# A change to a kernel

A Trainium2 kernel in Tile for eight cores. Each change is traced through the code before it is run; then its result is given, and at the end why.

## The inputs

From the reference program:

~~~python
D_MODEL = 1024
BATCH = 1
SEQ = 256
DEPTH = 1
MIX_WIDTH = D_MODEL
HEAD_DIM = 64
ATTN_WIDTH = MIX_WIDTH // 2
N_ATTN_HEADS = ATTN_WIDTH // HEAD_DIM
CONV_WIDTH = MIX_WIDTH - ATTN_WIDTH
CONV_GROUPS = 8
CONV_KERNEL = 31
MOBA_BLOCK = 256
MOBA_TOPK = 3
Q_CHUNK = 32
N_BUCKETS = 32
MAX_DISTANCE = 1024
FFN_HIDDEN = 2816
FFN_CONV = 3
EPS = 1e-6
NEG = -1e30
kernel_name = "hymba_moba_conformer_convffn_adaln"
_drawn_inputs = setup_float32
def setup_float32(seed: int = 0) -> dict:
    key = jax.random.key(0)
    ks = jax.random.split(key, 20)
    D, F = D_MODEL, FFN_HIDDEN
    n_in = 3 * ATTN_WIDTH + 2 * CONV_WIDTH
    nrm = jax.random.normal
    f32 = jnp.float32
    return {
        "x": nrm(ks[0], (BATCH, SEQ, D), f32),
        "c": nrm(ks[1], (BATCH, D), f32),
        "rel_bias": 0.5 * nrm(ks[2], (N_ATTN_HEADS, N_BUCKETS), f32),
        "ada_w": 0.5 * D ** -0.5 * nrm(ks[3], (DEPTH, D, 6 * D), f32),
        "ada_b": 0.02 * nrm(ks[4], (DEPTH, 6 * D), f32),
        "norm1_g": 1.0 + 0.05 * nrm(ks[5], (DEPTH, D), f32),
        "w_in": D ** -0.5 * nrm(ks[6], (DEPTH, D, n_in), f32),
        "q_norm_g": 1.0 + 0.05 * nrm(ks[7], (DEPTH, HEAD_DIM), f32),
        "k_norm_g": 1.0 + 0.05 * nrm(ks[8], (DEPTH, HEAD_DIM), f32),
        "conv_dw_w": CONV_KERNEL ** -0.5 * nrm(ks[9], (DEPTH, CONV_KERNEL, CONV_WIDTH), f32),
        "conv_dw_b": 0.02 * nrm(ks[10], (DEPTH, CONV_WIDTH), f32),
        "conv_norm_g": 1.0 + 0.05 * nrm(ks[11], (DEPTH, CONV_WIDTH), f32),
        "conv_norm_b": 0.02 * nrm(ks[12], (DEPTH, CONV_WIDTH), f32),
        "w_out": MIX_WIDTH ** -0.5 * nrm(ks[13], (DEPTH, MIX_WIDTH, D), f32),
        "norm2_g": 1.0 + 0.05 * nrm(ks[14], (DEPTH, D), f32),
        "w_up": D ** -0.5 * nrm(ks[15], (DEPTH, D, 2 * F), f32),
        "ffn_dw_w": FFN_CONV ** -0.5 * nrm(ks[16], (DEPTH, FFN_CONV, 2 * F), f32),
        "ffn_dw_b": 0.02 * nrm(ks[17], (DEPTH, 2 * F), f32),
        "w_down": F ** -0.5 * nrm(ks[18], (DEPTH, F, D), f32),
    }
def setup_float32(seed=0):
    import zlib
    import numpy as np
    out = dict(_drawn_inputs(seed))
    spreads = {}
    factors = {'rel_bias': 2.933,
     'ada_b': 2.775,
     'norm1_g': 6.585,
     'q_norm_g': 8.0,
     'k_norm_g': 8.0,
     'conv_dw_b': 8.0,
     'conv_norm_g': 7.189,
     'conv_norm_b': 29.733,
     'norm2_g': 3.757,
     'ffn_dw_b': 8.0}
    for name, (base, spread) in spreads.items():
        noise = np.random.default_rng([zlib.crc32(name.encode()), seed]).standard_normal(out[name].shape)
        drawn = base * np.exp(spread * noise) if base else spread * noise
        out[name] = __import__('jax').numpy.asarray(drawn.astype(out[name].dtype))
    for name, factor in factors.items():
        out[name] = (out[name] * factor).astype(out[name].dtype)
    return out
def setup_inputs():
    return {k: jnp.asarray(v).astype(jnp.bfloat16) for k, v in setup_float32(0).items()}
~~~

## The kernel

This version passes the check below.

~~~python
import numpy as np
import concourse.bass as bass
from concourse import mybir
AF = mybir.ActivationFunctionType
ALU = mybir.AluOpType
AX = mybir.AxisListType
BF = mybir.dt.bfloat16
FH = mybir.dt.float16
F32 = mybir.dt.float32
ALL8 = ("core_a", "core_b", "hbm")
BUCKET_STARTS = [0, 1, 2, 3, 4, 5, 6, 7, 8, 9, 10, 11, 12, 13, 14, 15, 16, 21, 27, 35, 46, 59, 77, 99, 128, 166, 216]
EPS = 1e-6
def input_shard_spec():
    return {
        "c": (None, ALL8),
        "rel_bias": (ALL8, None),
        "ada_w": (None, ALL8, None),
        "conv_dw_w": (None, None, ALL8),
        "conv_dw_b": (None, ALL8),
        "conv_norm_g": (None, ALL8),
        "conv_norm_b": (None, ALL8),
        "w_out": (None, None, ALL8),
        "w_down": (None, None, ALL8),
    }
def _onehot():
    import ml_dtypes
    oh = np.zeros((33, 384), np.float32)
    starts = np.array(BUCKET_STARTS)
    for j in range(384):
        d = j - 127
        oh[int(np.searchsorted(starts, d, side="right")) - 1 if d >= 0 else 32, j] = 1.0
    return oh.astype(ml_dtypes.bfloat16)
def _eye():
    import ml_dtypes
    return np.eye(128, dtype=np.float32).astype(ml_dtypes.bfloat16)
def kernel(tc, ins, outs):
    nc = tc.nc
    out = outs[0]
    V, S, G, T, SP = nc.vector, nc.scalar, nc.gpsimd, nc.tensor, nc.sync
    pid = SP.partition_id()
    oh_dram = nc.inline_tensor(_onehot(), name="t5_onehot")
    rank_dram = nc.inline_tensor(np.repeat(np.eye(8, dtype=np.float32)[:, None, :], 128, axis=1), name="rank_onehot")
    eye_dram = nc.inline_tensor(_eye(), name="eye128")
    ET = mybir.EngineType
    with tc.sbuf_pool(name="sb", bufs=1) as sb, tc.psum_pool(name="ps", bufs=1) as pp, tc.tile_pool(name="dr", bufs=1, space=bass.MemoryType.DRAM) as dr:
        with tc.manual_schedule(engines={ET.PE, ET.Activation, ET.DVE, ET.Pool, ET.SP}):
            body(tc, ins, out, V, S, G, T, SP, pid, sb, pp, dr, oh_dram, rank_dram, eye_dram)
def body(tc, ins, out, V, S, G, T, SP, pid, sb, pp, dr, oh_dram, rank_dram, eye_dram):
    def st(shape, dt, name):
        return sb.tile(shape, dt, name=name)
    def mm(name):
        return pp.tile([128, 512], F32, name=name, tag="mm", bufs=6)
    def sm(name):
        return pp.tile([128, 512], F32, name=name, tag="sm", bufs=2)
    def after(inst, *earlier):
        for e in earlier:
            tc.add_manual_dep(inst.ins, e.ins.name, mybir.DependencyInfo(mybir.DependencyClass.Sync, mybir.DependencyReason.DATA), reason="order")
        return inst
    c_t = st([128, 1], BF, "c_t")
    ada = st([128, 6144], BF, "ada")
    x_t = st([128, 2, 1024], BF, "x_t")
    eyeb = st([128, 128], BF, "eyeb")
    win = st([128, 8, 5, 64], BF, "win")
    stg1 = st([56, 128], BF, "stg1")
    stgA = st([16, 128], BF, "stgA")
    stgB = st([128, 128], BF, "stgB")
    stg3 = st([128, 736], BF, "stg3")
    oh = st([33, 384], BF, "oh")
    relc = st([33, 1], BF, "relc")
    rk = st([128, 8], F32, "rk")
    xo = st([128, 2, 128], BF, "xo")
    wout = st([128, 8, 128], BF, "wout")
    wupf = st([128, 5664], BF, "wup")
    wup = wupf[:, 0:5632].rearrange("p (k j n) -> p k j n", k=8, j=2)
    wdn = st([128, 3, 8, 128], BF, "wdn")
    m1s = st([128, 16], F32, "m1s")
    m1r = st([128, 8, 16], F32, "m1r")
    m2s = st([128, 32], F32, "m2s")
    m2r = st([128, 8, 32], F32, "m2r")
    ys = st([128, 256], BF, "ys")
    yr = st([128, 8, 256], BF, "yr")
    zs = st([128, 256], BF, "zs")
    zr = st([128, 8, 256], BF, "zr")
    qs = st([128, 2], F32, "qs")
    qr = st([128, 8, 2], F32, "qr")
    PT = ((0, 128), (128, 128))
    hr = [[st([128, (8, 8, 6)[i], 128], BF, f"hr{a}{i}") for i in range(3)] for a in range(2)]
    fs = [st([128, 128], BF, f"fs{a}") for a in range(2)]
    fr = [st([128, 8, 128], BF, f"fr{a}") for a in range(2)]
    onef = st([128, 384], FH, "onef")
    V.memset(onef[:], 1.0)
    V.memset(relc[32:33, :], -1e30)
    V.memset(stgA[0:1, 0:64], 0.0)
    V.memset(stgB[:], 0.0)
    V.memset(stg3[:], 0.0)
    SP.dma_start(out=ada[:, 0:1024], in_=ins["ada_w"][0, :, 0:1024])
    S.dma_start(out=c_t[:], in_=ins["c"][0].rearrange("(p o) -> p o", o=1))
    SP.dma_start(out=x_t[:, 0, :], in_=ins["x"][0, 0:128, :])
    SP.dma_start(out=ada[:, 1024:2048], in_=ins["ada_w"][0, :, 1024:2048])
    S.preload_act_table_set("natural_log_exp_and_others")
    S.dma_start(out=stg1[0:48, :], in_=ins["ada_b"][0].rearrange("(r f) -> r f", f=128))
    S.dma_start(out=x_t[:, 1, 0:768], in_=ins["x"][0, 128:256, 0:768])
    SP.dma_start(out=x_t[:, 1, 768:1024], in_=ins["x"][0, 128:256, 768:1024])
    S.dma_start(out=eyeb[:], in_=eye_dram[:])
    wi = ins["w_in"][0].rearrange("(k p) (j n) -> p k j n", p=128, j=5)[:, :, :, bass.ds(pid * 64, 64)]
    SP.dma_start(out=win[:, :, 2, :], in_=wi[:, :, 1, :])
    G.dma_start(out=stg1[48:56, :], in_=ins["norm1_g"][0].rearrange("(r f) -> r f", f=128))
    G.dma_start(out=relc[0:32, :], in_=ins["rel_bias"][0].rearrange("(p o) -> p o", o=1))
    G.dma_start(out=stgA[0:1, 64:128], in_=ins["conv_dw_w"][0, 0:1, :])
    G.dma_start(out=stgA[1:16, :].rearrange("s (two c) -> s two c", two=2), in_=ins["conv_dw_w"][0, 1:31, :].rearrange("(s two) c -> s two c", two=2))
    G.dma_start(out=oh[:], in_=oh_dram[:])
    fpar = st([128, 6, 4], F32, "fpar")
    mhalf = st([128, 2], F32, "mhalf")
    G.memset(fpar[:], 0.0)
    G.memset(mhalf[:], -0.5)
    o64 = st([128, 128], BF, "o64")
    csq = st([128, 256], BF, "csq")
    qk = st([128, 2, 256], FH, "qk")
    keK = st([128, 256], BF, "keK")
    keQ = st([128, 256], BF, "keQ")
    cvb = st([128, 1], FH, "cvb")
    v_t = st([128, 2, 128], BF, "v_t")
    yn = st([128, 2, 128], BF, "yn")
    cw = st([128, 16, 128], FH, "cw")
    bd = st([128, 128], BF, "bd")
    oneb = st([128, 128], BF, "oneb")
    ok1 = st([128, 1], BF, "ok1")
    epst = st([128, 1], F32, "epst")
    ainp = st([128, 288], FH, "ainp")
    V.memset(epst[:], EPS)
    V.memset(oneb[:], 1.0)
    V.memset(o64[:], 1.0 / 64)
    V.memset(csq[0:64, :], 0.0)
    V.memset(qk[64:128, :, :], 0.0)
    V.memset(cvb[0:64, :], 0.0)
    V.memset(v_t[:, :, 64:128], 1.0)
    V.memset(yn[:, :, 64:128], 0.0)
    V.memset(cw[:, :, 0:64], 0.0)
    V.memset(ok1[:], 1.0 / 1024)
    V.memset(keK[64:128, :], 0.0)
    V.memset(keQ[0:64, :], 0.0)
    V.memset(ainp[:, 0:32], 0.0)
    G.memset(wupf[:, 5632:5664], 0.0)
    V.memset(bd[:], 0.0)
    V.memset(bd[0:64, 0:64], 1.0 / 64)
    V.memset(bd[64:128, 64:128], 1.0 / 64)
    def warm(n, w=256, p=None):
        p = mm("warm") if p is None else p
        for _ in range(n):
            T.matmul(p[:, 0:w], lhsT=onef[:, 0:128], rhs=onef[:, 0:w], start=True, stop=True)
    with tc.collective(
        replica_groups=[list(range(8))],
        shared_outs=[m1r[:], m2r[:], yr[:], zr[:], qr[:], *[t[:] for h in hr for t in h], *[t[:] for t in fr]],
        sems=20,
    ) as cc:
        sems = cc.sems
        def send(dst, src, i):
            n = cc.remote_dma_broadcast_einops(dst, src, remote_sem=sems[i], repeat="R p f -> S p R f")
            cc.wait_inc(sems[i], n, acquire=[dst])
        ce = st([128, 1], F32, "ce")
        cs = st([128, 1], FH, "cs")
        S.activation(ce[:], c_t[:], AF.Exp, scale=-1.0)
        V.tensor_scalar(out=ce[:], in0=ce[:], scalar1=1.0, scalar2=None, op0=ALU.add)
        V.reciprocal(ce[:], ce[:])
        V.tensor_tensor(out=cs[:], in0=c_t[:], in1=ce[:], op=ALU.mult)
        par = st([128, 56], F32, "par")
        hpA = st([128, 16], BF, "hpA")
        cenf = st([128, 128], FH, "cenf")
        cen = cenf[:, 64:128]
        G.memset(cenf[:, 0:64], 0.0)
        G.dma_start(out=stgB[0:1, 64:128], in_=ins["q_norm_g"][:])
        G.dma_start(out=stgB[1:2, 0:64], in_=ins["k_norm_g"][:])
        G.dma_start(out=stgB[2:3, 64:128], in_=ins["conv_dw_b"][:])
        G.dma_start(out=stgB[3:4, 64:128], in_=ins["conv_norm_g"][:])
        psm = sm("psm")
        warm(16)
        for i in range(16):
            if i == 8:
                warm(1)
            psml = T.matmul(psm[:, i:i + 1], lhsT=ada[:, i * 128:(i + 1) * 128], rhs=cs[:], start=True, stop=True)
        sq = st([128, 2, 512], BF, "sq")
        sv = st([128, 2, 512], BF, "sv")
        ss = st([128, 2, 3], F32, "ss")
        rxs = st([128, 3], F32, "rxs")
        rx = st([128, 2], F32, "rx")
        dgx = st([128, 2, 128], FH, "dgx")
        def sqa(a, lo, n, c):
            S.activation(sq[:, a, 0:n], x_t[:, a, lo:lo + n], AF.Square, accum_out=ss[:, 0, c:c + 1])
        def sqv(a, lo, n, c):
            return V.scalar_tensor_tensor(out=sv[:, a, 0:n], in0=x_t[:, a, lo:lo + n], scalar=1.0, in1=x_t[:, a, lo:lo + n], op0=ALU.mult, op1=ALU.mult, accum_out=ss[:, 1, c:c + 1])
        sqa(0, 0, 512, 0)
        sqv(0, 512, 512, 0)
        V.tensor_scalar(out=rxs[:, 0:1], in0=ss[:, 1, 0:1], scalar1=1024 * EPS, scalar2=None, op0=ALU.add)
        S.activation(rx[:, 0:1], ss[:, 0, 0:1], AF.Ln, bias=rxs[:, 0:1])
        S.activation(rx[:, 0:1], rx[:, 0:1], AF.Exp, scale=-0.5)
        m1 = V.tensor_copy(m1s[:], psm[:, 0:16])
        send(m1r[:], m1s[:], 0)
        G.dma_start(out=stgB[5:13, :], in_=ins["norm2_g"][0].rearrange("(r f) -> r f", f=128))
        G.dma_start(out=stgB[4:5, 64:128], in_=ins["conv_norm_b"][:])
        sqa(1, 0, 288, 1)
        sqv(1, 288, 480, 1)
        sqa(1, 768, 256, 2)
        V.scalar_tensor_tensor(out=rxs[:, 1:2], in0=ss[:, 0, 1:2], scalar=1024 * EPS, in1=ss[:, 1, 1:2], op0=ALU.add, op1=ALU.add)
        S.activation(rx[:, 1:2], ss[:, 0, 2:3], AF.Ln, bias=rxs[:, 1:2])
        S.activation(rx[:, 1:2], rx[:, 1:2], AF.Exp, scale=-0.5)
        after(SP.dma_start(out=win[:, :, 3, :], in_=wi[:, :, 4, :]), psml)
        SP.dma_start(out=win[:, :, 0, :], in_=wi[:, :, 3, :])
        SP.dma_start(out=win[:, 0:4, 1, :], in_=wi[:, 0:4, 0, :])
        SP.dma_start(out=win[:, 4:8, 1, :], in_=wi[:, 4:8, 0, :])
        SP.dma_start(out=rk[:], in_=rank_dram[bass.ds(pid, 1), :, :].rearrange("o p f -> p (o f)"))
        ps1 = sm("ps1")
        T.matmul(ps1[:, 64:80], lhsT=stgA[:], rhs=eyeb[0:16, 0:16], start=True, stop=True)
        T.matmul(ps1[:, 0:56], lhsT=stg1[:], rhs=eyeb[0:56, 0:56], start=True, stop=True)
        ps4 = mm("ps4")
        T.matmul(ps4[:, 0:384], lhsT=relc[:, 0:1].broadcast_to([33, 128]), rhs=oh[:], start=True, stop=True)
        warm(4)
        def mkdgx(a):
            V.tensor_scalar(out=dgx[:, a, :], in0=eyeb[:], scalar1=rx[:, a:a + 1], scalar2=32.0, op0=ALU.mult, op1=ALU.mult)
        mkdgx(0)
        V.tensor_copy(par[:], ps1[:, 0:56])
        mod = st([128, 48], F32, "mod")
        s1 = st([128, 8], F32, "s1")
        V.tensor_reduce(out=mod[:, 0:16], in_=m1r[:].rearrange("p r c -> p c r"), op=ALU.add, axis=AX.X)
        V.tensor_tensor(out=mod[:, 0:16], in0=mod[:, 0:16], in1=par[:, 0:16], op=ALU.add)
        V.scalar_tensor_tensor(out=s1[:], in0=mod[:, 8:16], scalar=1.0, in1=par[:, 48:56], op0=ALU.add, op1=ALU.mult)
        mkdgx(1)
        for h in range(2):
            V.tensor_scalar(out=cen[h * 64:(h + 1) * 64, :], in0=eyeb[h * 64:(h + 1) * 64, h * 64:(h + 1) * 64], scalar1=-1.0 / 64, scalar2=None, op0=ALU.add)
        V.tensor_copy(hpA[:], ps1[:, 64:80])
        tb = st([128, 384], BF, "tb")
        S.activation(tb[:], ps4[:, 0:384], AF.Copy)
        tdr = dr.tile([128 * 384], BF, name="tdr")
        SP.dma_start(out=tdr[:].rearrange("(p f) -> p f", f=384), in_=tb[:])
        SP.dma_start(out=win[:, :, 4, :], in_=wi[:, :, 2, :])
        G.tensor_tensor(out=cw[:, :, 64:128], in0=cen.rearrange("p (o b) -> p o b", o=1).broadcast_to([128, 16, 64]), in1=hpA[:].rearrange("p (a o) -> p a o", o=1).broadcast_to([128, 16, 64]), op=ALU.mult)
        pst = [mm(f"pst{g}") for g in range(4)]
        KO = (2, 0, 3, 1, 6, 4, 7, 5)
        for a in range(2):
            for k in (2, 3, 0, 1, 6, 7, 4, 5):
                T.matmul(pst[k // 2][:, (k % 2) * 256 + a * 128:(k % 2) * 256 + (a + 1) * 128], lhsT=x_t[:, a, k * 128:(k + 1) * 128], rhs=dgx[:, a, :], start=True, stop=True)
        xn = st([128, 8, 256], FH, "xn")
        for k in KO:
            src = pst[k // 2][:, (k % 2) * 256:(k % 2 + 1) * 256]
            if k // 2 % 2 == 0:
                V.scalar_tensor_tensor(out=xn[:, k, :], in0=src, scalar=s1[:, k:k + 1], in1=mod[:, k:k + 1].broadcast_to([128, 256]), op0=ALU.mult, op1=ALU.add)
            else:
                S.activation(xn[:, k, :], src, AF.Identity, scale=s1[:, k:k + 1], bias=mod[:, k:k + 1])
        SP.dma_start(out=ada[:, 2048:3072], in_=ins["ada_w"][0, :, 2048:3072])
        SP.dma_start(out=ada[:, 3072:4096], in_=ins["ada_w"][0, :, 3072:4096])
        SP.dma_start(out=stg3[0:3, 0:704].rearrange("k (j n) -> k j n", j=2), in_=ins["ffn_dw_w"][0].rearrange("k (j n) -> k j n", j=2)[:, :, bass.ds(pid * 352, 352)])
        SP.dma_start(out=stg3[3:4, 0:704].rearrange("k (j n) -> k j n", j=2), in_=ins["ffn_dw_b"][:].rearrange("k (j n) -> k j n", j=2)[:, :, bass.ds(pid * 352, 352)])
        biasT = st([128, 256], BF, "biasT")
        SP.dma_start(out=biasT[:], in_=tdr[127:127 + 128 * 383].rearrange("(p f) -> p f", f=383)[:, 0:256])
        SP.dma_start(out=ada[:, 4096:6144], in_=ins["ada_w"][0, :, 4096:6144])
        wo = ins["w_out"][0]
        SP.dma_start(out=wout[0:64, :, :].rearrange("p q n -> p (q n)"), in_=wo[0:512, :].rearrange("(p q) n -> p (q n)", q=8))
        SP.dma_start(out=wout[64:128, :, :].rearrange("p q n -> p (q n)"), in_=wo[512:1024, :].rearrange("(p q) n -> p (q n)", q=8))
        wu = ins["w_up"][0].rearrange("(k p) (j n) -> p k j n", p=128, j=2)[:, :, :, bass.ds(pid * 352, 352)]
        SP.dma_start(out=xo[:], in_=ins["x"][0].rearrange("(a p) d -> p a d", p=128)[:, :, bass.ds(pid * 128, 128)])
        SP.dma_start(out=wup[:, :, 1, :], in_=wu[:, :, 1, :])
        psK, psQ = mm("psK"), mm("psQ")
        def proj(ps, lo, ks):
            for k in ks:
                T.matmul(ps[:, 0:256], lhsT=win[:, k, lo:lo + 2, :].rearrange("p a b -> p (a b)"), rhs=xn[:, k, :], start=(k == KO[0]), stop=(k == KO[7]))
        rke = st([128, 256], F32, "rke")
        e1 = st([64, 256], F32, "e1")
        H0, H1 = slice(0, 128), slice(128, 256)
        psS, psT = mm("psS"), mm("psT")
        psC = [mm("psC0"), mm("psC1")]
        hpB = st([128, 13], F32, "hpB")
        ps2 = sm("ps2")
        pm = sm("pm")
        gq = st([128, 1], F32, "gq")
        cbb = st([128, 1], F32, "cbb")
        MI = (128, 128, 96)
        proj(psK, 2, KO[0:4])
        proj(psQ, 0, KO[0:2])
        proj(psK, 2, KO[4:6])
        proj(psQ, 0, KO[2:4])
        proj(psK, 2, KO[6:8])
        proj(psQ, 0, KO[4:6])
        T.matmul(ps2[:, 0:13], lhsT=stgB[:], rhs=eyeb[:, 0:13], start=True, stop=True)
        V.tensor_copy(hpB[:], ps2[:, 0:13])
        S.activation(e1[:], psK[64:128, 0:256], AF.Exp, scale=-1.0)
        S.activation(keK[0:64, :], psK[0:64, 0:256], AF.Square)
        for h in (H0, H1):
            V.tensor_scalar(out=e1[:, h], in0=e1[:, h], scalar1=1e30, scalar2=1.0, op0=ALU.min, op1=ALU.add)
        V.tensor_scalar(out=gq[64:128, :], in0=hpB[64:128, 0:1], scalar1=0.125, scalar2=None, op0=ALU.mult)
        V.tensor_copy(cvb[64:128, :], hpB[64:128, 2:3])
        proj(psQ, 0, KO[6:8])
        T.matmul(pm[:, 0:256], lhsT=bd[:], rhs=keK[:], start=True, stop=False)
        S.activation(keQ[64:128, :], psQ[64:128, 0:256], AF.Square)
        S.activation(e1[:, H0], e1[:, H0], AF.Ln)
        S.activation(e1[:, H0], e1[:, H0], AF.Exp, scale=-1.0)
        V.reciprocal(e1[:, H1], e1[:, H1])
        for a in range(2):
            for k in range(8):
                T.matmul(psC[1][:, 128 + a * 64:128 + (a + 1) * 64], lhsT=xn[:, k, a * 128:(a + 1) * 128], rhs=win[:, k, 4, :], start=(k == 0), stop=(k == 7))
            if a == 0:
                T.matmul(pm[:, 0:256], lhsT=bd[:], rhs=keQ[:], start=False, stop=True)
        def mod2(js):
            for i in js:
                d = 32 + (i if i < 8 else i + 16 if i < 16 else i - 8)
                T.matmul(ps2[:, d:d + 1], lhsT=ada[:, 2048 + i * 128:2048 + (i + 1) * 128], rhs=cs[:], start=True, stop=True)
        S.activation(rke[:], pm[:, 0:256], AF.Ln, bias=epst[:])
        S.activation(rke[:], rke[:], AF.Exp, scale=-0.5)
        S.activation(v_t[:, :, 0:64], psC[1][:, 128:256].rearrange("p (a b) -> p a b", a=2), AF.Copy)
        def gated(t):
            V.tensor_tensor(out=ainp[64:128, 30 + t:158 + t], in0=psQ[0:64, t:t + 128], in1=e1[:, t:t + 128], op=ALU.mult)
            V.tensor_tensor(out=ainp[0:64, 31 + t:159 + t], in0=psQ[0:64, t:t + 128], in1=e1[:, t:t + 128], op=ALU.mult)
        mod2(range(16))
        T.matmul(psS[:, 0:128], lhsT=biasT[:, 0:128], rhs=eyeb[:], start=True, stop=False)
        T.matmul(psS[:, 128:256], lhsT=biasT[:, 128:256], rhs=eyeb[:], start=False, stop=False)
        T.matmul(psS[:, 256:384], lhsT=biasT[:, 0:128], rhs=eyeb[:], start=False, stop=False)
        T.matmul(psT[:, 0:256], lhsT=eyeb[:], rhs=biasT[:, 0:256], start=True, stop=False)
        T.matmul(psT[:, 256:384], lhsT=eyeb[:], rhs=biasT[:, 0:128], start=False, stop=False)
        gated(0)
        V.scalar_tensor_tensor(out=qk[0:64, 0, :], in0=psK[0:64, 0:256], scalar=hpB[0:64, 1:2], in1=rke[0:64, :], op0=ALU.mult, op1=ALU.mult)
        V.scalar_tensor_tensor(out=qk[0:64, 1, :], in0=psQ[64:128, 0:256], scalar=gq[64:128, :], in1=rke[64:128, :], op0=ALU.mult, op1=ALU.mult)
        gated(128)
        def conv(h, js):
            for j in js:
                T.matmul(psC[h][:, 0:128], lhsT=cw[:, j, :], rhs=ainp[:, 2 * j + h * 128:2 * j + h * 128 + 128], start=(j == 0), stop=(j == 15))
        conv(0, range(8))
        T.matmul(ps2[:, 16:17], lhsT=cenf[:], rhs=cvb[:], start=True, stop=True)
        V.tensor_copy(cbb[64:128, :], ps2[64:128, 16:17])
        conv(0, range(8, 12))
        T.matmul(psS[:, 0:128], lhsT=qk[:, 1, 0:128], rhs=qk[:, 0, 0:128], start=False, stop=False)
        T.matmul(psS[:, 128:384], lhsT=qk[:, 1, 128:256], rhs=qk[:, 0, :], start=False, stop=True)
        T.matmul(psT[:, 0:256], lhsT=qk[:, 0, 0:128], rhs=qk[:, 1, :], start=False, stop=False)
        T.matmul(psT[:, 256:384], lhsT=qk[:, 0, 128:256], rhs=qk[:, 1, 128:256], start=False, stop=False)
        conv(0, range(12, 16))
        conv(1, range(8))
        for j in range(2):
            for i in range(3):
                T.matmul(ps2[:, 64 + (j * 3 + i) * 4:64 + (j * 3 + i + 1) * 4], lhsT=stg3[:, j * 352 + i * 128:j * 352 + (i + 1) * 128], rhs=eyeb[:, 0:4], start=True, stop=True)
        mod2(range(16, 24))
        nm = st([128, 2], F32, "nm")
        dn = st([128, 2, 128], BF, "dn")
        cz = st([128, 256], F32, "cz")
        zc = st([128, 256], F32, "zc")
        pv = sm("pv")
        pT = st([128, 384], BF, "pT")
        rv = st([128, 2], F32, "rv")
        rvh = st([128, 2], FH, "rvh")
        V.tensor_reduce(out=nm[:, 0:1], in_=psS[:, 0:128], op=ALU.max, axis=AX.X, negate=True)
        S.activation(dn[:, 0, :], eyeb[:], AF.Copy, scale=nm[:, 0:1])
        V.tensor_reduce(out=nm[:, 1:2], in_=psS[:, 128:384], op=ALU.max, axis=AX.X, negate=True)
        V.tensor_scalar(out=dn[:, 1, :], in0=eyeb[:], scalar1=nm[:, 1:2], scalar2=None, op0=ALU.mult)
        S.activation(csq[64:128, H0], psC[0][64:128, 0:128], AF.Square, bias=cbb[64:128, :])
        T.matmul(psT[:, 0:256], lhsT=oneb[:], rhs=dn[:].rearrange("p a b -> p (a b)"), start=False, stop=False)
        T.matmul(psT[:, 256:384], lhsT=oneb[:], rhs=dn[:, 1, :], start=False, stop=True)
        mod2(range(24, 32))
        T.matmul(pv[:, 0:1], lhsT=csq[:, H0], rhs=o64[:, 0:1], start=True, stop=True)
        conv(1, range(8, 16))
        pte = S.activation(pT[:], psT[:, 0:384], AF.Exp)
        S.preload_act_table_set("silu_and_others")
        gjunk = st([128, 4, 8], F32, "gjunk")
        gpar = st([128, 4], F32, "gpar")
        for c, (src, lo, add) in enumerate(((par, 16, 0.0), (par, 32, 1.0), (par, 40, 0.0), (hpB, 5, 0.0))):
            gj = V.scalar_tensor_tensor(out=gjunk[:, c, :], in0=src[:, lo:lo + 8], scalar=add, in1=rk[:], op0=ALU.add, op1=ALU.mult, accum_out=gpar[:, c:c + 1])
        V.tensor_scalar(out=zc[64:128, H0], in0=psC[0][64:128, 0:128], scalar1=cbb[64:128, :], scalar2=None, op0=ALU.add)
        m2c = V.tensor_copy(m2s[:], ps2[:, 32:64])
        send(m2r[:], m2s[:], 3)
        after(SP.dma_start(out=wup[:, 0:3, 0, :], in_=wu[:, 0:3, 0, :]), m2c)
        SP.dma_start(out=wup[:, 3:5, 0, :], in_=wu[:, 3:5, 0, :])
        def rvar(h, src):
            V.tensor_scalar(out=rv[:, h:h + 1], in0=src, scalar1=EPS, scalar2=None, op0=ALU.add)
            G.tensor_tensor(out=rvh[:, h:h + 1], in0=rv[:, h:h + 1], in1=mhalf[:, 0:1], op=ALU.pow)
        def rmul(h):
            T.matmul(pv[:, 128 + h * 128:256 + h * 128], lhsT=rvh[:, h:h + 1].broadcast_to([128, 128]), rhs=eyeb[:], start=True, stop=True)
        rvar(0, pv[:, 0:1])
        for i in range(3):
            V.tensor_copy(fpar[0:MI[i], i:6:3, :], ps2[0:MI[i], 64:88].rearrange("p (j c) -> p j c", c=4)[:, i:6:3, :])
        fdg = st([128, 6, 3, 128], BF, "fdg")
        def mkfdg(j):
            G.tensor_tensor(out=fdg[:, j, :, :], in0=eyeb[:].rearrange("p (o b) -> p o b", o=1).broadcast_to([128, 3, 128]), in1=fpar[:, j, 0:3].rearrange("p (a o) -> p a o", o=1).broadcast_to([128, 3, 128]), op=ALU.mult)
        V.tensor_scalar(out=zc[64:128, H1], in0=psC[1][64:128, 0:128], scalar1=cbb[64:128, :], scalar2=None, op0=ALU.add)
        psY, psL = mm("psY"), mm("psL")
        T.matmul(psY[:, 0:65], lhsT=pT[:, 0:128], rhs=v_t[:, 0, 0:65], start=True, stop=True)
        T.matmul(psY[:, 65:130], lhsT=pT[:, 128:256], rhs=v_t[:, 0, 0:65], start=True, stop=False)
        T.matmul(psY[:, 65:130], lhsT=pT[:, 256:384], rhs=v_t[:, 1, 0:65], start=False, stop=True)
        rmul(0)
        warm(2)
        rl = st([128, 2], F32, "rl")
        V.reciprocal(rl[:], psY[:, 0:130].rearrange("p (a c) -> p a c", a=2)[:, :, 64])
        V.tensor_tensor(out=csq[64:128, H1], in0=zc[64:128, H1], in1=zc[64:128, H1], op=ALU.mult)
        psx = mm("psx")
        T.matmul(psx[:, 256:257], lhsT=csq[:, H1], rhs=o64[:, 0:1], start=True, stop=True)
        V.tensor_tensor(out=yn[:, :, 0:64], in0=psY[:, 0:130].rearrange("p (a c) -> p a c", a=2)[:, :, 0:64], in1=rl[:].rearrange("p (a o) -> p a o", o=1).broadcast_to([128, 2, 64]), op=ALU.mult)
        V.tensor_tensor(out=cz[64:128, H0], in0=pv[64:128, 128:256], in1=zc[64:128, H0], op=ALU.mult)
        msh = st([128, 8], F32, "msh")
        sh2 = st([128, 8], FH, "sh2")
        for a in range(2):
            T.matmul(psL[:, a * 128:(a + 1) * 128], lhsT=yn[:, a, :], rhs=eyeb[:], start=True, stop=True)
        rvar(1, psx[:, 256:257])
        for a in range(2):
            T.matmul(psx[:, a * 128:(a + 1) * 128], lhsT=xo[:, a, :], rhs=eyeb[:], start=True, stop=True)
        psB = sm("psB")
        nB = st([128, 6], F32, "nB")
        G.memset(nB[:], 0.0)
        def shift(j, ks=range(8)):
            for k in ks:
                for i in (range(3) if k < 7 else (2, 1, 0)):
                    m = MI[i]
                    T.matmul(psB[0:m, j * 3 + i:j * 3 + i + 1], lhsT=wup[:, k, j, i * 128:i * 128 + m], rhs=sh2[:, k:k + 1], start=(k == 0 and i == 0), stop=(k == 7 and i == 0))
        warm(3)
        rmul(1)
        def ysend(half, lo, n, i):
            rows = slice(half * 64, half * 64 + 64)
            k = cc.remote_dma_broadcast_einops(yr[rows, :, lo:lo + n], ys[rows, lo:lo + n], remote_sem=sems[i], repeat="R (p q) f -> S (R p) q f", sizes={"q": 8})
            cc.wait_inc(sems[i], k, acquire=[yr[rows, :, lo:lo + n]])
        silu0 = S.activation(ys[64:128, 0:96], cz[64:128, 0:96], AF.Silu, scale=hpB[64:128, 3:4], bias=hpB[64:128, 4:5])
        ysend(1, 0, 96, 2)
        xoT = st([128, 256], F32, "xoT")
        S.activation(xoT[:], psx[:, 0:256], AF.Copy)
        V.tensor_copy(ys[0:64, :], psL[0:64, 0:256])
        V.tensor_reduce(out=msh[:], in_=m2r[:, :, 24:32].rearrange("p r c -> p c r"), op=ALU.add, axis=AX.X)
        ysend(0, 0, 96, 1)
        ysend(0, 96, 160, 18)
        V.tensor_tensor(out=sh2[:], in0=msh[:], in1=par[:, 24:32], op=ALU.add)
        shift(1, range(8))
        shift(0, range(2))
        V.tensor_tensor(out=cz[64:128, H1], in0=pv[64:128, 256:384], in1=zc[64:128, H1], op=ALU.mult)
        V.tensor_reduce(out=mod[:, 16:40], in_=m2r[:, :, 0:24].rearrange("p r c -> p c r"), op=ALU.add, axis=AX.X)
        gown = st([128, 3], F32, "gown")
        gacc = st([128, 3], F32, "gacc")
        gs = st([128, 1], F32, "gs")
        def pick(c):
            V.scalar_tensor_tensor(out=gjunk[:, c, :], in0=mod[:, 16 + c * 8:24 + c * 8], scalar=1.0, in1=rk[:], op0=ALU.mult, op1=ALU.mult, accum_out=gacc[:, c:c + 1])
        pick(0)
        pick(1)
        for lo, n, i in ((96, 96, 14), (192, 64, 19)):
            sil = S.activation(ys[64:128, lo:lo + n], cz[64:128, lo:lo + n], AF.Silu, scale=hpB[64:128, 3:4], bias=hpB[64:128, 4:5])
            ysend(1, lo, n, i)
            if lo == 96:
                after(SP.dma_start(out=wup[:, 5:7, 0, :], in_=wu[:, 5:7, 0, :]), sil)
                SP.dma_start(out=wup[:, 7:8, 0, :], in_=wu[:, 7:8, 0, :])
        mkfdg(4)
        V.scalar_tensor_tensor(out=gown[:, 1:2], in0=gacc[:, 1:2], scalar=gpar[:, 1:2], in1=gpar[:, 3:4], op0=ALU.add, op1=ALU.mult)
        V.tensor_tensor(out=gown[:, 0:1], in0=gacc[:, 0:1], in1=gpar[:, 0:1], op=ALU.add)
        pick(2)
        xs = st([128, 256], F32, "xs")
        V.tensor_scalar(out=xs[:, 0:64], in0=psx[:, 0:64], scalar1=gown[:, 1:2], scalar2=None, op0=ALU.mult)
        V.tensor_tensor(out=gs[:], in0=gown[:, 0:1], in1=gown[:, 1:2], op=ALU.mult)
        V.tensor_tensor(out=gown[:, 2:3], in0=gacc[:, 2:3], in1=gpar[:, 2:3], op=ALU.add)
        S.activation(xs[:, 64:256], psx[:, 64:256], AF.Copy, scale=gown[:, 1:2])
        dg2 = st([128, 128], FH, "dg2")
        g2r = st([128, 128], F32, "g2r")
        x2T = st([128, 2, 128], FH, "x2T")
        def zsend(lo, n, i):
            send(zr[:, :, lo:lo + n], zs[:, lo:lo + n], i)
        OC = ((0, 64), (64, 32), (96, 96), (192, 64))
        psO = [None] * 4
        x2f = st([128, 256], F32, "x2f")
        for c, (lo, n) in enumerate(OC):
            psO[c] = mm(f"psO{c}")
            for r in range(8):
                T.matmul(psO[c][:, 0:n], lhsT=wout[:, r, :], rhs=yr[:, r, lo:lo + n], start=(r == 0), stop=(r == 7))
            if c == 1:
                shift(0, range(2, 5))
                V.scalar_tensor_tensor(out=zs[:, 0:64], in0=psO[0][:, 0:64], scalar=gs[:], in1=xs[:, 0:64], op0=ALU.mult, op1=ALU.add)
                zsend(0, 64, 4)
                V.tensor_scalar(out=dg2[:], in0=eyeb[:], scalar1=gown[:, 2:3], scalar2=None, op0=ALU.mult)
        def zstep(c, lo, n):
            o = lo - OC[c][0]
            V.scalar_tensor_tensor(out=zs[:, lo:lo + n], in0=psO[c][:, o:o + n], scalar=gs[:], in1=xs[:, lo:lo + n], op0=ALU.mult, op1=ALU.add)
        def xstep(c):
            lo, n = OC[c]
            V.scalar_tensor_tensor(out=x2f[:, lo:lo + n], in0=psO[c][:, 0:n], scalar=gown[:, 0:1], in1=xoT[:, lo:lo + n], op0=ALU.mult, op1=ALU.add)
        mkfdg(5)
        mkfdg(3)
        zstep(1, 64, 32)
        for c in range(4):
            xstep(c)
        zstep(2, 96, 32)
        zsend(64, 64, 10)
        zstep(2, 128, 64)
        zstep(3, 192, 64)
        x2h = st([128, 256], FH, "x2h")
        sq2 = st([128, 256], BF, "sq2")
        for lo, n in ((0, 192), (192, 64)):
            S.activation(sq2[:, lo:lo + n], x2f[:, lo:lo + n], AF.Square)
        pg = mm("pg")
        T.matmul(pg[:, 0:128], lhsT=onef[:, 0:128], rhs=dg2[:], start=True, stop=True)
        S.activation(g2r[:], pg[:, 0:128], AF.Copy)
        shift(0, range(5, 8))
        rbc = st([128, 256], F32, "rbc")
        hid = [[st([128, PT[a][1]], BF, f"hid{a}{i}") for i in range(3)] for a in range(2)]
        sg = [[st([128, PT[a][1]], BF, f"sg{a}{i}") for i in range(3)] for a in range(2)]
        psU, pd = {}, {}
        G3, U3 = [(1, i) for i in range(3)], [(0, i) for i in range(3)]
        order = [U3[0], G3[0], U3[1], G3[1], U3[2], G3[2]]
        ut = [[st([128, PT[a][1]], F32, f"ut{a}{i}") for i in range(6)] for a in range(2)]
        uw = [[st([128, 2, PT[a][1]], F32, f"uw{a}{i}") for i in range(6)] for a in range(2)]
        def pu(a, j, i):
            if (a, i) not in psU:
                psU[a, i] = mm(f"pu{a}{i}")
            return psU[a, i][:, j * 128:(j + 1) * 128]
        def up(a, j, i, lo=None, n=None, ks=range(8)):
            if lo is None:
                lo, n = (PT[a], (64, 64))[a == 0]
            o = lo - PT[a][0]
            p = pu(a, j, i)
            for k in ks:
                w0 = k * 704 + j * 352 + i * 128
                T.matmul(p[:, o:o + n], lhsT=wupf[:, w0:w0 + 128], rhs=zr[:, k, lo:lo + n], start=(k == 0), stop=(k == 7))
        def scale2(a, i):
            m = MI[i]
            lo, n = PT[a]
            V.tensor_tensor(out=hb[0:m, i:6:3, 2 + lo:2 + lo + n], in0=psU[a, i][0:m, 0:256].rearrange("p (j n) -> p j n", j=2), in1=rbc[0:m, lo:lo + n].rearrange("p (o n) -> p o n", o=1).broadcast_to([m, 2, n]), op=ALU.mult)
        def scale(a, j, i):
            m, jj = MI[i], j * 3 + i
            lo, n = PT[a]
            V.tensor_tensor(out=hb[0:m, jj, 2 + lo:2 + lo + n], in0=pu(a, j, i)[0:m, 0:n], in1=rbc[0:m, lo:lo + n], op=ALU.mult)
        pcs = {}
        def conv(a, j, i):
            m, jj = MI[i], j * 3 + i
            lo, n = PT[a]
            pc = pcs[a, j, i] = (mm, sm)[j](f"pc{a}{jj}")
            for k in range(3):
                T.matmul(pc[:, 0:n], lhsT=fdg[0:m, jj, k, :], rhs=hb[0:m, jj, k + lo:k + lo + n], start=(k == 0), stop=(k == 2))
        def silu(a, i):
            m, jj = MI[i], 3 + i
            src = pcs[a, 1, i][0:m, 0:PT[a][1]] if (a, 1, i) in pcs else ut[a][jj][0:m, :]
            S.activation(sg[a][i][0:m, :], src, AF.Silu, bias=bp[0:m, jj:jj + 1])
        def fuse(a, i):
            m = MI[i]
            V.scalar_tensor_tensor(out=hid[a][i][0:m, :], in0=pcs[a, 0, i][0:m, 0:PT[a][1]], scalar=bp[0:m, i:i + 1], in1=sg[a][i][0:m, :], op0=ALU.add, op1=ALU.mult)
        def tap(a, i, k):
            m = MI[i % 3]
            lo, n = PT[a]
            dst = ut[a][i][0:m, :] if k == 2 else uw[a][i][0:m, k, :]
            S.activation(dst, hb[0:m, i, k + lo:k + lo + n], AF.Identity, scale=fpar[0:m, i, k:k + 1], **({"bias": bp[0:m, i:i + 1]} if k == 2 and i < 3 else {}))
        def stt(a, i, k):
            m = MI[i % 3]
            lo, n = PT[a]
            t = ut[a][i][0:m, :]
            V.scalar_tensor_tensor(out=t, in0=hb[0:m, i, k + lo:k + lo + n], scalar=fpar[0:m, i, k:k + 1], in1=t, op0=ALU.mult, op1=ALU.add)
        def ptap(a, i, k):
            m = MI[i % 3]
            lo, n = PT[a]
            G.tensor_scalar(out=uw[a][i][0:m, k, :], in0=hb[0:m, i, k + lo:k + lo + n], scalar1=fpar[0:m, i, k:k + 1], scalar2=None, op0=ALU.mult)
        def tadd(a, i, k):
            m = MI[i % 3]
            V.tensor_tensor(out=ut[a][i][0:m, :], in0=ut[a][i][0:m, :], in1=uw[a][i][0:m, k, :], op=ALU.add)
        def tsum(a, i, k):
            m = MI[i % 3]
            G.tensor_tensor(out=ut[a][i][0:m, :], in0=ut[a][i][0:m, :], in1=uw[a][i][0:m, k, :], op=ALU.add)
        def gate(a, i):
            m = MI[i]
            V.tensor_tensor(out=hid[a][i][0:m, :], in0=ut[a][i][0:m, :], in1=sg[a][i][0:m, :], op=ALU.mult)
        def ship(a, i):
            s = (6, 7, 8, 9, 11, 12)[a * 3 + i]
            n = cc.remote_dma_broadcast_einops(hr[a][i][:], hid[a][i][0:MI[i], :], remote_sem=sems[s], repeat="R (p q) f -> S (R p) q f", sizes={"p": 16})
            cc.wait_inc(sems[s], n, acquire=[hr[a][i][:]])
        dn_seen = [0, 0]
        def down(a, i, lo=0, hi=8):
            rs = range(lo, min(hi, (8, 8, 6)[i]))
            parts = ((0, 128),) if a == 0 else ((0, 64), (64, 64))
            for c, n in parts:
                if (a, c) not in pd:
                    pd[a, c] = mm(f"pd{a}{c}")
                for x, r in enumerate(rs):
                    T.matmul(pd[a, c][:, 0:n], lhsT=hr[a][i][:, r, :], rhs=wdn[:, i, r, c:c + n], start=(dn_seen[a] + x == 0), stop=(dn_seen[a] + x == 21))
            dn_seen[a] += len(rs)
        for j, i in order[:3]:
            up(0, j, i, 0, 64)
        psr = sm("psr")
        for a in range(2):
            T.matmul(psr[:, a:a + 1], lhsT=sq2[:, a * 128:(a + 1) * 128], rhs=ok1[:], start=True, stop=True)
        for j, i in order[3:]:
            up(0, j, i, 0, 64)
        qsl = V.tensor_scalar(out=qs[:], in0=psr[:, 0:2], scalar1=EPS / 8, scalar2=None, op0=ALU.add)
        send(qr[:], qs[:], 5)
        zsend(128, 128, 13)
        mkfdg(2)
        V.tensor_copy(x2h[:], x2f[:])
        for i in range(3):
            q = (8, 8, 6)[i]
            ld = SP.dma_start(out=wdn[:, i, 0:q, :].rearrange("p q n -> p (q n)"), in_=ins["w_down"][0].rearrange("(r h) n -> r h n", h=352)[:, i * 128:i * 128 + q * 16, :].rearrange("r (p q) n -> r p (q n)", q=q))
            if i == 0:
                after(ld, qsl)
        for i in range(3):
            V.tensor_scalar(out=nB[0:MI[i], i:6:3], in0=psB[0:MI[i], i:6:3], scalar1=-1.0, scalar2=None, op0=ALU.mult)
        hb = st([128, 6, 258], BF, "hb")
        for h in range(2):
            V.tensor_copy(hb[:, :, h], nB[:])
        wsum = st([128, 6], F32, "wsum")
        bp = st([128, 6], F32, "bp")
        V.tensor_reduce(out=wsum[:], in_=fpar[:, :, 0:3], op=ALU.add, axis=AX.X)
        r2 = st([128, 2], F32, "r2")
        r2r = V.tensor_reduce(out=r2[:], in_=qr[:].rearrange("p r c -> p c r"), op=ALU.add, axis=AX.X)
        V.tensor_tensor(out=bp[:], in0=wsum[:], in1=nB[:], op=ALU.mult)
        V.tensor_tensor(out=bp[:], in0=fpar[:, :, 3], in1=bp[:], op=ALU.subtract)
        r2h = st([128, 2], FH, "r2h")
        for a in range(2):
            G.tensor_tensor(out=r2h[:, a:a + 1], in0=r2[:, a:a + 1], in1=mhalf[:, a:a + 1], op=ALU.pow)
        for j, i in order[2:4] + order[:2]:
            up(0, j, i, 64, 64)
        pq = [sm("pq0"), sm("pq1")]
        def bcast(a):
            T.matmul(pq[a][:, 0:128], lhsT=r2h[:, a:a + 1].broadcast_to([128, 128]), rhs=eyeb[:], start=True, stop=True)
            S.activation(rbc[:, a * 128:(a + 1) * 128], pq[a][:, 0:128], AF.Copy)
        def resid():
            px = pcs["px"] = sm("px")
            for a in range(2):
                T.matmul(px[:, a * 128:(a + 1) * 128], lhsT=x2h[:, a * 128:(a + 1) * 128], rhs=eyeb[:], start=True, stop=True)
        def resid2():
            S.activation(x2T[:], pcs["px"][:, 0:256].rearrange("p (a b) -> p a b", a=2), AF.Copy)
        bcast(0)
        plan = (
            (up, 1, 1, 0), (scale2, 0, 1), (scale2, 0, 0), (bcast, 1), (tap, 0, 1, 2), (up, 1, 0, 0),
            (tap, 0, 0, 1), (conv, 0, 1, 1), (tap, 0, 0, 2), (scale, 1, 1, 0), (stt, 0, 1, 1), (scale, 1, 0, 0),
            (ptap, 0, 0, 0), (up, 0, 1, 2), (silu, 0, 1), (tsum, 0, 0, 1), (stt, 0, 1, 0), (up, 0, 0, 2),
            (tsum, 0, 0, 0), (conv, 0, 1, 0), (tap, 1, 0, 2), (scale2, 0, 2), (silu, 0, 0), (up, 1, 1, 1),
            (gate, 0, 1), (conv, 1, 1, 0), (up, 1, 0, 1), (silu, 1, 0), (conv, 0, 1, 2), (silu, 0, 2),
            (stt, 1, 0, 1), (gate, 0, 0), (stt, 1, 0, 0), (conv, 0, 0, 2), (scale, 1, 0, 1), (gate, 1, 0),
            (fuse, 0, 2), (up, 1, 0, 2), (scale, 1, 1, 1), (ship, 0, 1), (up, 1, 1, 2), (tap, 1, 1, 2),
            (stt, 1, 1, 1), (conv, 1, 1, 1), (down, 0, 1, 0, 4), (down, 0, 1, 4, 8), (silu, 1, 1), (scale, 1, 1, 2),
            (stt, 1, 1, 0), (ship, 0, 0), (scale, 1, 0, 2), (ship, 0, 2), (gate, 1, 1), (conv, 1, 1, 2),
            (resid,), (conv, 1, 0, 2), (down, 0, 2, 3, 6), (down, 0, 0, 0, 4), (silu, 1, 2), (ship, 1, 0),
            (down, 0, 0, 4, 8), (down, 0, 2, 0, 3), (down, 1, 0, 4, 8), (down, 1, 0, 0, 4), (ship, 1, 1), (down, 1, 1, 4, 8),
            (fuse, 1, 2), (ship, 1, 2), (resid2,), (down, 1, 1, 0, 4), (down, 1, 2, 0, 8),
        )
        for f, *args in plan:
            f(*args)
        fm = [st([128, 128], FH, f"fm{a}") for a in range(2)]
        def fmul(a, c, n):
            V.tensor_tensor(out=fm[a][:, c:c + n], in0=pd[a, c][:, 0:n], in1=g2r[:, c:c + n], op=ALU.mult)
        def fadd(a, c, n, i):
            r = V.tensor_tensor(out=fs[a][:, c:c + n], in0=fm[a][:, c:c + n], in1=x2T[:, a, c:c + n], op=ALU.add)
            send(fr[a][:, :, c:c + n], fs[a][:, c:c + n], i)
            return r
        fmul(0, 0, 128)
        fadd(0, 0, 128, 15)
        fmul(1, 0, 64)
        fadd(1, 0, 64, 16)
        fmul(1, 64, 64)
        last = fadd(1, 64, 64, 17)
        for a in range(2):
            after(SP.dma_start(out=out[0, a * 128:(a + 1) * 128, :], in_=fr[a][:].rearrange("p r f -> p (r f)")), last)
~~~

## The check

Each version is built for the chip and then run in the instruction-level simulator with its race detector on. The run must end, and the outputs must be finite and agree with the reference within bounds. A version can fail by a data race, a semaphore race, a deadlock, NaN or inf, wrong values, a read of memory that it has not written, or a refusal by the build. The simulator fills memory that was never written with NaN and refuses most reads of bytes that still belong to an earlier tile. Tile gives a tile its slot at its first write; tiles of one tag take their slots in the order in which the code first writes them, while other ready work may be reordered; a deadlock over slots is found when the kernel is built. The race detector takes semaphore waits and drains, with what follows from them, as order. Queue order serves between TensorE's matmuls and transposes, except in the row-tile case below; on another engine it does not order a compute instruction's write after an earlier compute instruction's read, whatever the distance. It also counts as data races, when nothing orders them, two engines on one PSUM bank and 32-partition quadrant, reads included; two matmuls from different row tiles of one tiling mode into one bank and quadrant; and two Pool instructions in which different Q7 cores both read or both write the same 16 partitions, the cores being counted from each operand's start partition. A wait on an engine's compute instruction covers its earlier compute instructions. Most reads of SBUF or PSUM bytes last written under another tensor's name are refused, padding included.

## Change 1, to the kernel above

~~~diff
--- before.py
+++ after.py
@@ -414,36 +414,35 @@
         ysend(1, 0, 96, 2)
         xoT = st([128, 256], F32, "xoT")
         S.activation(xoT[:], psx[:, 0:256], AF.Copy)
-        V.tensor_copy(ys[0:64, :], psL[0:64, 0:256])
-        V.tensor_reduce(out=msh[:], in_=m2r[:, :, 24:32].rearrange("p r c -> p c r"), op=ALU.add, axis=AX.X)
-        ysend(0, 0, 96, 1)
-        ysend(0, 96, 160, 18)
-        V.tensor_tensor(out=sh2[:], in0=msh[:], in1=par[:, 24:32], op=ALU.add)
-        shift(1, range(8))
-        shift(0, range(2))
-        V.tensor_tensor(out=cz[64:128, H1], in0=pv[64:128, 256:384], in1=zc[64:128, H1], op=ALU.mult)
-        V.tensor_reduce(out=mod[:, 16:40], in_=m2r[:, :, 0:24].rearrange("p r c -> p c r"), op=ALU.add, axis=AX.X)
         gown = st([128, 3], F32, "gown")
         gacc = st([128, 3], F32, "gacc")
         gs = st([128, 1], F32, "gs")
         def pick(c):
             V.scalar_tensor_tensor(out=gjunk[:, c, :], in0=mod[:, 16 + c * 8:24 + c * 8], scalar=1.0, in1=rk[:], op0=ALU.mult, op1=ALU.mult, accum_out=gacc[:, c:c + 1])
+        V.tensor_reduce(out=mod[:, 16:40], in_=m2r[:, :, 0:24].rearrange("p r c -> p c r"), op=ALU.add, axis=AX.X)
+        ysc = V.tensor_copy(ys[0:64, :], psL[0:64, 0:256])
+        V.tensor_reduce(out=msh[:], in_=m2r[:, :, 24:32].rearrange("p r c -> p c r"), op=ALU.add, axis=AX.X)
+        ysend(0, 0, 96, 1)
+        ysend(0, 96, 160, 18)
+        V.tensor_tensor(out=sh2[:], in0=msh[:], in1=par[:, 24:32], op=ALU.add)
+        V.scalar_tensor_tensor(out=gown[:, 1:2], in0=gacc[:, 1:2], scalar=gpar[:, 1:2], in1=gpar[:, 3:4], op0=ALU.add, op1=ALU.mult)
+        V.tensor_tensor(out=gown[:, 0:1], in0=gacc[:, 0:1], in1=gpar[:, 0:1], op=ALU.add)
+        czi = V.tensor_tensor(out=cz[64:128, H1], in0=pv[64:128, 256:384], in1=zc[64:128, H1], op=ALU.mult)
+        V.tensor_tensor(out=gs[:], in0=gown[:, 0:1], in1=gown[:, 1:2], op=ALU.mult)
+        V.tensor_tensor(out=gown[:, 2:3], in0=gacc[:, 2:3], in1=gpar[:, 2:3], op=ALU.add)
+        shift(1, range(7))
         pick(0)
         pick(1)
+        after(SP.dma_start(out=wup[:, 5:6, 0, :], in_=wu[:, 5:6, 0, :]), ysc)
+        after(SP.dma_start(out=wup[:, 6:7, 0, :], in_=wu[:, 6:7, 0, :]), czi)
         for lo, n, i in ((96, 96, 14), (192, 64, 19)):
             sil = S.activation(ys[64:128, lo:lo + n], cz[64:128, lo:lo + n], AF.Silu, scale=hpB[64:128, 3:4], bias=hpB[64:128, 4:5])
             ysend(1, lo, n, i)
-            if lo == 96:
-                after(SP.dma_start(out=wup[:, 5:7, 0, :], in_=wu[:, 5:7, 0, :]), sil)
-                SP.dma_start(out=wup[:, 7:8, 0, :], in_=wu[:, 7:8, 0, :])
+        after(SP.dma_start(out=wup[:, 7:8, 0, :], in_=wu[:, 7:8, 0, :]), sil)
         mkfdg(4)
-        V.scalar_tensor_tensor(out=gown[:, 1:2], in0=gacc[:, 1:2], scalar=gpar[:, 1:2], in1=gpar[:, 3:4], op0=ALU.add, op1=ALU.mult)
-        V.tensor_tensor(out=gown[:, 0:1], in0=gacc[:, 0:1], in1=gpar[:, 0:1], op=ALU.add)
         pick(2)
         xs = st([128, 256], F32, "xs")
         V.tensor_scalar(out=xs[:, 0:64], in0=psx[:, 0:64], scalar1=gown[:, 1:2], scalar2=None, op0=ALU.mult)
-        V.tensor_tensor(out=gs[:], in0=gown[:, 0:1], in1=gown[:, 1:2], op=ALU.mult)
-        V.tensor_tensor(out=gown[:, 2:3], in0=gacc[:, 2:3], in1=gpar[:, 2:3], op=ALU.add)
         S.activation(xs[:, 64:256], psx[:, 64:256], AF.Copy, scale=gown[:, 1:2])
         dg2 = st([128, 128], FH, "dg2")
         g2r = st([128, 128], F32, "g2r")
@@ -458,7 +457,8 @@
             for r in range(8):
                 T.matmul(psO[c][:, 0:n], lhsT=wout[:, r, :], rhs=yr[:, r, lo:lo + n], start=(r == 0), stop=(r == 7))
             if c == 1:
-                shift(0, range(2, 5))
+                shift(1, range(7, 8))
+                shift(0, range(4))
                 V.scalar_tensor_tensor(out=zs[:, 0:64], in0=psO[0][:, 0:64], scalar=gs[:], in1=xs[:, 0:64], op0=ALU.mult, op1=ALU.add)
                 zsend(0, 64, 4)
                 V.tensor_scalar(out=dg2[:], in0=eyeb[:], scalar1=gown[:, 2:3], scalar2=None, op0=ALU.mult)
@@ -484,7 +484,8 @@
         pg = mm("pg")
         T.matmul(pg[:, 0:128], lhsT=onef[:, 0:128], rhs=dg2[:], start=True, stop=True)
         S.activation(g2r[:], pg[:, 0:128], AF.Copy)
-        shift(0, range(5, 8))
+        warm(4)
+        shift(0, range(4, 8))
         rbc = st([128, 256], F32, "rbc")
         hid = [[st([128, PT[a][1]], BF, f"hid{a}{i}") for i in range(3)] for a in range(2)]
         sg = [[st([128, PT[a][1]], BF, f"sg{a}{i}") for i in range(3)] for a in range(2)]
~~~

### Trace

1. The diff by hunk.
 - Hunk 1 (DVE block after `xoT`): the `mod[:, 16:40]` reduce moves ahead of the `ys[0:64]` copy. Handles `ysc` and `czi` are added.
 - Hunk 1, the four small ops: those writing `gown[:, 1:2]`, `gown[:, 0:1]`, `gs` and `gown[:, 2:3]` move above `pick(0)`, `pick(1)` and `pick(2)`.
 - Hunk 1, PE: `shift(1, range(8))` and `shift(0, range(2))` become `shift(1, range(7))`; this touches `psB` (tag `sm`), `wup` and `sh2`.
 - Hunk 1, SP: the load of `wup` rows 5:7 is split into 5:6 after `ysc` and 6:7 after `czi`; row 7:8 now follows the last `sil`.
 - Hunk 2: in the `c == 1` branch, `shift(1, range(7, 8))` and `shift(0, range(4))` replace `shift(0, range(2, 5))`.
 - Hunk 3: `warm(4)` is added (one more `mm` tile), and `shift(0, range(4, 8))` replaces `range(5, 8)`.

2. Does the early `mod` reduce close a cycle with the sends? It reads `m2r[:, :, 0:24]`, which `send(m2r[:], m2s[:], 3)` delivers and whose wait acquires `m2r[:]`. Every core issues that send much earlier, from `m2c`, a copy of `ps2[:, 32:64]`. None of the instructions feeding `m2s` depends on `ys`. The `ys` copy now sits behind that arrival on DVE, as the `msh` reduce already did. Only a delay results; no core's send 3 waits for a peer's `ysend`. Semaphores 1, 18, 14 and 19 keep their numbers and one use each.

3. Do the four moved ops have their inputs? The printed order on DVE is now: `mod` reduce, `ysc`, `msh` reduce, `sh2`, `gown[:, 1:2]`, `gown[:, 0:1]`, `czi`, `gs`, `gown[:, 2:3]`, then `pick(0)`, `pick(1)`, later `pick(2)`. The first of them is `V.scalar_tensor_tensor(out=gown[:, 1:2], in0=gacc[:, 1:2], scalar=gpar[:, 1:2], in1=gpar[:, 3:4], ...)`. `gpar` columns 0 to 3 were written in the loop that ends at `gj`, so that operand is sound.

4. Who writes `gacc`? The name appears in `gacc = st([128, 3], F32, "gacc")`, in `pick` as `accum_out=gacc[:, c:c + 1]`, and as a read in the ops of step 3. There is no memset of it and no other writer. Column 1 is written by `pick(1)`, column 0 by `pick(0)`, column 2 by `pick(2)`. In the version before, each read followed its pick: `pick(0)`, `pick(1)`, then `gown[:, 1:2]` and `gown[:, 0:1]`; `pick(2)`, then `gown[:, 2:3]`. After the diff all three reads precede all three writes.

5. Could the scheduler restore the old order? The body runs inside `tc.manual_schedule(engines={... ET.DVE ...})`, which names DVE, so the written order is that engine's order. Even without it, dependencies follow the order of tracing: a read traced before a write gives write-after-read, so `pick(1)` must follow the read. No `after` edge points the other way. `def pick` only defines the function at the point where it was moved; it issues nothing until called.

6. What do the bytes hold at that read? The pool `sb` has `bufs=1`, and `gacc` has its own name and hence its own tag. It gets its slot at its first write, which is `pick(0)`, after the reads. No earlier tile under the name `gacc` supplies data. The 128 x 3 fp32 values at the read are therefore not written by anything under that name: never-written bytes, which the simulator fills with NaN, or bytes that another tile owned, which it refuses. The same holds for columns 0 and 2.

7. Where would the value go if the read were allowed? `gown[:, 1:2]` feeds `xs`, `gs` feeds `zs`, `gown[:, 0:1]` feeds `x2f`, and `gown[:, 2:3]` feeds `dg2`. Each reaches the output, so nothing masks it. The read precedes every such use.

8. Is the `psB` accumulation still right? `shift` sets `start` at `k == 0 and i == 0` only. The Trainium skill's PSUM page says that such a matmul clears the bank's written bits, not its data, over the quadrants it writes, and that two groups open at once in one bank and quadrant cannot both use such a matmul: the second clears the first group's bits, and partial sums are lost. The first trip of `shift(1, range(7))` starts at column 3; k = 3 adds; the last trip is k = 6. In the `c == 1` branch `shift(1, range(7, 8))` goes before `shift(0, range(4))`, so group 1's last add lands before group 0's start at column 0 clears the bits. Columns 0 to 2 then overwrite on k = 0 and add for k = 1..7. TensorE matmuls finish in program order, so this closes.

9. Are the `wup` rows loaded before their reads? `shift(1, ...)` reads j = 1, loaded whole earlier. `shift(0, range(4))` needs j = 0 rows 0 to 3, from the 0:3 and 3:5 loads. `shift(0, range(4, 8))` needs rows 4 to 7; all three split loads are traced earlier and Tile waits for them. SP's dependence on `ysc`, `czi` and the last `sil` is on ops that need none of these rows, so no cycle arises. The row ranges 5:6, 6:7 and 7:8 cover the old 5:8 exactly.

10. Does `warm(4)` stall a slot? It is one `mm` tile first written after `pg`; `psO0` to `psO3`, `pg` and this make six. The `psO` readers are traced earlier and wait for nothing on PE after that point. The warm tile has no reader and frees when its four matmuls end. The following `pu` tiles then find freed slots. Its operand `onef` was filled at the top.

11. Weighing: the shift split, the loads and the warm tile close. The `gacc` reads of step 4 do not: they come before the only writers on every schedule, on every core. The forecast is a read of memory that was never written, met at the `gown[:, 1:2]` op; should the run continue instead, the consequence would be NaN in the output.

Verdict before the run: it reads memory that it has not written, or goes out of bounds (chance of passing: 2 in 100).

### Result

The version read memory that it had not written, or went out of bounds.

~~~text
concourse.bass_interp.WorkerFailure: Worker process crashed during simulation: 2 (exit code 1), 3 (exit code 1), 4 (exit code 1), 5 (exit code 1), 6 (exit code 1), 7 (exit code 1)
Worker 2 raised RuntimeError: Attempt to read data for sbuf tensor gacc_569 (id: 96) accessed memory that's uninitialized
(The other workers' errors are in this exception's `raised`, and on stderr.)
~~~

## Trying a fix

Step 4 found it, with steps 5 and 6. Worker 2's `gacc_569 (id: 96)`, uninitialized in SBUF, is the `gacc` read ahead of every pick. Each pick must precede its reader; moving picks up keeps the early `gown` and `gs` operations. Columns 0, 1 and 2 all need this.

~~~diff
--- before.py
+++ after.py
@@ -426,12 +426,13 @@
         ysend(0, 96, 160, 18)
         V.tensor_tensor(out=sh2[:], in0=msh[:], in1=par[:, 24:32], op=ALU.add)
+        pick(0)
+        pick(1)
         V.scalar_tensor_tensor(out=gown[:, 1:2], in0=gacc[:, 1:2], scalar=gpar[:, 1:2], in1=gpar[:, 3:4], op0=ALU.add, op1=ALU.mult)
         V.tensor_tensor(out=gown[:, 0:1], in0=gacc[:, 0:1], in1=gpar[:, 0:1], op=ALU.add)
         czi = V.tensor_tensor(out=cz[64:128, H1], in0=pv[64:128, 256:384], in1=zc[64:128, H1], op=ALU.mult)
         V.tensor_tensor(out=gs[:], in0=gown[:, 0:1], in1=gown[:, 1:2], op=ALU.mult)
+        pick(2)
         V.tensor_tensor(out=gown[:, 2:3], in0=gacc[:, 2:3], in1=gpar[:, 2:3], op=ALU.add)
         shift(1, range(7))
-        pick(0)
-        pick(1)
         after(SP.dma_start(out=wup[:, 5:6, 0, :], in_=wu[:, 5:6, 0, :]), ysc)
         after(SP.dma_start(out=wup[:, 6:7, 0, :], in_=wu[:, 6:7, 0, :]), czi)
@@ -441,5 +442,4 @@
         after(SP.dma_start(out=wup[:, 7:8, 0, :], in_=wu[:, 7:8, 0, :]), sil)
         mkfdg(4)
-        pick(2)
         xs = st([128, 256], F32, "xs")
         V.tensor_scalar(out=xs[:, 0:64], in0=psx[:, 0:64], scalar1=gown[:, 1:2], scalar2=None, op0=ALU.mult)
~~~

The `mod[:, 16:40]` reduce already precedes the new pick positions, and `rk`, `gpar` and `gjunk` exist there. Columns 0 and 1 are then written before the first two `gown` operations, and column 2 before the third. No tile, semaphore or send is added by the repair. The remaining risk is a fault hidden behind the stop, in the split `psB` groups, the `wup` edges or the extra `mm` tile; steps 8 to 10 close these, so a pass is likely. Chance of passing: 90 in 100.

The patched version passed the check.

The pass confirms the cause: with every pick ahead of its reader, the fault is cured and no check is loosened. No `after` edge or tile is added. The `mod` reduce and the four small operations stay early, though `gown[:, 1:2]`, `gown[:, 0:1]` and `czi` now stand behind two picks on DVE. The split shifts, `wup` loads and `warm(4)` passed together, none tested alone, and the patched version was not run on a chip.

## Why change 1 failed

The check refuses a vector op's read of bytes that were never written, and Tile takes its dependencies from the traced order, so a writer traced later cannot supply an earlier read. Before the change, the lines were protected by that order alone: `pick(0)` and `pick(1)` stood ahead of the first two `gown` operations and `pick(2)` ahead of the third.

A chip would be harmed too (not run): whatever bytes lay there would enter `gown` and `gs`, and through `zs`, `x2f` and `dg2` the output.

The trace in hindsight. Step 4 decided it, by listing every writer of `gacc` and finding all three reads ahead of them; step 5 closed the escape by reordering. Step 6 left open whether the bytes were never written or another tile's, and the message settles that for the simulator. The patched version keeps the split `shift` calls, the three `wup` loads, the early `mod` reduce and `warm(4)`, so its pass bears out the conclusions of steps 2, 8, 9 and 10 in the simulator. Step 10's remark that the following `pu` tiles find freed slots was asserted without walking each slot's release; the pass shows that no deadlock over slots arises, not that no tile waits for one.

To carry over. When a block of small vector ops is moved earlier, list for each operand its every writer, `accum_out` included, and check that the calls which issue the writers it needs still stand ahead of the read; moving a helper's `def` issues nothing.
